# A change to a kernel

A Trainium2 kernel in raw Bass. Each change is traced through the code before it is run; then its result is given, and at the end why.

## The inputs

From the reference program:

~~~python
D_MODEL = 1024
BATCH = 1
SEQ = 512
DEPTH = 1
HEAD_DIM = 64
NSA_HEADS = 8
NSA_KV_HEADS = 2
NSA_REP = NSA_HEADS // NSA_KV_HEADS
CMP_LEN = 32
CMP_STRIDE = 16
CMP_HID = 256
SEL_LEN = 64
SEL_TOPN = 16
WINDOW = 512
SEL_FORCE = 1e4
MLA_HEADS = 8
Q_LORA = 256
KV_LORA = 128
QK_NOPE = 64
QK_ROPE = 32
V_DIM = 64
ROPE_THETA = 10000.0
N_BUCKETS = 32
MAX_DISTANCE = 2048
PEER_HEADS = 8
PEER_NKEYS = 128
PEER_EXPERTS = PEER_NKEYS * PEER_NKEYS
PEER_QDIM = 256
PEER_TOPK = 16
PEER_CHUNK = 128
Q_BLOCK = 128
EPS = 1e-6
NEG = -1e30
NSA_WIDTH = NSA_HEADS * HEAD_DIM
MLA_WIDTH = MLA_HEADS * V_DIM
KV_WIDTH = NSA_KV_HEADS * HEAD_DIM
IN_SIZES = (NSA_WIDTH,) + (KV_WIDTH,) * 6 + (3 * NSA_HEADS, Q_LORA, KV_LORA, QK_ROPE)
IN_TOTAL = NSA_WIDTH + 6 * KV_WIDTH + 3 * NSA_HEADS + Q_LORA + KV_LORA + QK_ROPE
kernel_name = "hymba_nsa_mla_peer_block"
_drawn_inputs = setup_inputs
def setup_inputs(seed: int = 0) -> dict:
    key = jax.random.key(seed)
    k = jax.random.split(key, 26)
    L = DEPTH
    def nrm(kk, shape, scale):
        return jax.random.normal(kk, shape, jnp.float32) * scale
    def gain(kk, shape):
        return 1.0 + 0.05 * jax.random.normal(kk, shape, jnp.float32)
    positions = (jnp.arange(SEQ, dtype=jnp.int32)[None, :]
                 + jax.random.randint(k[1], (BATCH, 1), 0, 4096, dtype=jnp.int32))
    return {
        "x": nrm(k[0], (BATCH, SEQ, D_MODEL), 1.0),
        "positions": positions,
        "norm1_g": gain(k[2], (L, D_MODEL)),
        "w_in": nrm(k[3], (L, D_MODEL, IN_TOTAL), D_MODEL ** -0.5),
        "cmp_pos": nrm(k[4], (L, CMP_LEN, HEAD_DIM), 0.1),
        "cmp_k_w1": nrm(k[5], (L, CMP_LEN * HEAD_DIM, CMP_HID), (CMP_LEN * HEAD_DIM) ** -0.5),
        "cmp_k_w2": nrm(k[6], (L, CMP_HID, HEAD_DIM), CMP_HID ** -0.5),
        "cmp_v_w1": nrm(k[7], (L, CMP_LEN * HEAD_DIM, CMP_HID), (CMP_LEN * HEAD_DIM) ** -0.5),
        "cmp_v_w2": nrm(k[8], (L, CMP_HID, HEAD_DIM), CMP_HID ** -0.5),
        "t5_bias": nrm(k[9], (N_BUCKETS, NSA_HEADS), 0.5),
        "q_norm_g": gain(k[10], (L, Q_LORA)),
        "w_q_up": nrm(k[11], (L, Q_LORA, MLA_HEADS * (QK_NOPE + QK_ROPE)), Q_LORA ** -0.5),
        "kv_norm_g": gain(k[12], (L, KV_LORA)),
        "w_kv_up": nrm(k[13], (L, KV_LORA, MLA_HEADS * (QK_NOPE + V_DIM)), KV_LORA ** -0.5),
        "grp_norm_nsa": gain(k[14], (L, NSA_WIDTH)),
        "grp_norm_mla": gain(k[15], (L, MLA_WIDTH)),
        "w_out": nrm(k[16], (L, NSA_WIDTH + MLA_WIDTH, D_MODEL), (NSA_WIDTH + MLA_WIDTH) ** -0.5),
        "norm2_g": gain(k[17], (L, D_MODEL)),
        "peer_wq": nrm(k[18], (L, D_MODEL, PEER_HEADS * PEER_QDIM), D_MODEL ** -0.5),
        "peer_keys1": nrm(k[19], (L, PEER_NKEYS, PEER_QDIM // 2), (PEER_QDIM // 2) ** -0.5),
        "peer_keys2": nrm(k[20], (L, PEER_NKEYS, PEER_QDIM // 2), (PEER_QDIM // 2) ** -0.5),
        "peer_u": nrm(k[21], (L, PEER_EXPERTS, D_MODEL), D_MODEL ** -0.5),
        "peer_v": nrm(k[22], (L, PEER_EXPERTS, D_MODEL), PEER_HEADS ** -0.5),
        "final_g": gain(k[23], (D_MODEL,)),
    }
def setup_inputs(seed=0):
    import zlib
    import numpy as np
    out = dict(_drawn_inputs(seed))
    spreads = {}
    factors = {}
    for name, (base, spread) in spreads.items():
        noise = np.random.default_rng([zlib.crc32(name.encode()), seed]).standard_normal(out[name].shape)
        drawn = base * np.exp(spread * noise) if base else spread * noise
        out[name] = jnp.asarray(drawn.astype(out[name].dtype))
    for name, factor in factors.items():
        out[name] = (out[name] * factor).astype(out[name].dtype)
    return out
~~~

## The kernel

This version passes the check below. Parts that the changes do not touch are left out, as marked.

~~~python
from contextlib import ExitStack
import numpy as np
import concourse.bass as bass
from concourse import mybir
F32 = mybir.dt.float32
F32R = mybir.dt.float32r
BF16 = mybir.dt.bfloat16
I32 = mybir.dt.int32
U32 = mybir.dt.uint32
ALU = mybir.AluOpType
ACT = mybir.ActivationFunctionType
X = mybir.AxisListType.X
P = 128
D = 1024
S = 512
QT = S // P
KD = D // P
DH = 64
# ... lines 19 to 33 left out
R_CQ, R_CKV, R_VS, R_VW, R_KR, R_G = 0, 256, 384, 512, 640, 672
# ... lines 35 to 39 left out
NKEYS = 128
TOPK = 16
PH = 8
GT = QT - 1
DT = GT * P
SLOTS = PH * TOPK
# ... lines 46 to 52 left out
class Region:
    def __init__(self, nc, start, end):
        self.nc, self.at, self.end = nc, start, end
    def take(self, name, shape, dt=F32):
        size = int(np.prod(shape[1:])) * (2 if dt == BF16 else 4)
        tensor = self.nc.alloc_sbuf_tensor_at(name, shape, dt, offset=self.at)
        self.at += (size + 31) // 32 * 32
        assert self.at <= self.end, (name, self.at, self.end)
        return tensor
# ... lines 62 to 69 left out
def project(nc, io, m, psum):
    with ExitStack() as ctx:
        sb = m.scratch().take
        m.spent = []
        def sem(name):
            m.spent.append(ctx.enter_context(nc.semaphore(name)))
            return m.spent[-1]
# ... lines 77 to 190 left out
        def _(act):
# ... lines 192 to 196 left out
            def split(i):
                w = ROW_W if i < C0 else D
                act.wait_ge(w_in[i % 2], 16 * (i // 2 + 1))
                if i >= 2:
                    act.wait_ge(tile_mm, i - 1)
                act.activation(w_hi[:, i % 2, 0:w], w_raw[:, i % 2, 0:w], ACT.Copy).then_inc(whi_ok, 1)
# ... lines 203 to 277 left out
        def _(dve):
# ... lines 279 to 283 left out
            def split(i):
                w = ROW_W if i < C0 else D
                dve.wait_ge(whi_ok, i + 1)
                dve.tensor_tensor(w_lo[:, i % 2, 0:w], w_raw[:, i % 2, 0:w], w_hi[:, i % 2, 0:w].bitcast(F32),
                                  ALU.subtract).then_inc(wlo_ok, 1)
            dve.memset(t5x[BUCKETS:BUCKETS + 1, :], NEG).then_inc(neg_ok, 1)
            for t in range(QT):
# ... lines 291 to 295 left out
                dve.tensor_scalar(stat[:, 1, t:t + 1], stat[:, 0, t:t + 1], 1.0 / D, EPS, ALU.mult, ALU.add).then_inc(x_var, 1)
# ... lines 297 to 300 left out
                dve.tensor_scalar(scale[:, t, :], m.eye[:, :], stat[:, 3, t:t + 1], None, ALU.mult).then_inc(x_dg, 1)
# ... lines 302 to 304 left out
            for k in range(KD):
                dve.wait_ge(hhi_ok, k + 1)
                dve.scalar_tensor_tensor(out=h_lo[:, k, :], in0=psum[:, k, :], scalar=g1[:, k:k + 1],
                                         in1=h_hi[:, k, :].bitcast(F32), op0=ALU.mult, op1=ALU.subtract).then_inc(h_ok, 1)
# ... lines 309 to 314 left out
            def angles():
# ... lines 316 to 320 left out
                dve.tensor_scalar(turns[:, 0, :], a, 1 / (2 * np.pi), None, ALU.mult).then_inc(step, 1)
# ... lines 322 to 332 left out
            def norms():
# ... lines 334 to 336 left out
                for t in range(QT):
                    dve.tensor_scalar(lat[:, t, 0:256], m.rows[:, t, R_CQ:R_CKV], m.lstat[:, 2, t:t + 1], None, ALU.mult)
                    dve.tensor_scalar(lat[:, t, 256:384], m.rows[:, t, R_CKV:R_VS], m.lstat[:, 2, QT + t:QT + t + 1],
                                      None, ALU.mult).then_inc(lat_ok, 1)
            def rotate_keys():
# ... lines 342 to 344 left out
                for n, (xx, tt) in enumerate(((k1, cos), (k2, sin), (k1, sin), (k2, cos))):
                    dve.tensor_tensor(kpart[:, n], xx, tt, ALU.mult).then_inc(step, 1)
# ... lines 347 to 350 left out
            def rotate_queries(t):
# ... lines 352 to 355 left out
                for n, (xx, tt) in enumerate(((q1, cos_t), (q2, sin_t), (q1, sin_t), (q2, cos_t))):
                    dve.tensor_tensor(part[:, n, t], xx, tt, ALU.mult).then_inc(step, 1)
# ... lines 358 to 362 left out
            def blocks():
                dve.wait_ge(pair_ok, 128)
                for c in range(2):
                    for g in range(GROUPS):
                        raw = pairs[:, c, g, :]
                        raw = bass.AP(tensor=raw.tensor, offset=raw.offset,
# ... lines 369 to 371 left out
            for j in range(N_COLS):
                if j % 2 == 1:
# ... lines 374 to 377 left out
                    else:
                        dve.tensor_scalar(m.qT[:, j - C_Q, :], psum[:, j, :], NSA_SCALE, None, ALU.mult).then_inc(cols_v, 1)
# ... lines 380 to 431 left out
        def _(pe):
# ... lines 433 to 447 left out
            for k in range(KD):
                pe.wait_ge(wlo_ok, k + 1)
                for t in range(QT):
                    ts = slice(t * P, (t + 1) * P)
                    for b, (lo, hi) in enumerate(((0, S), (S, ROW_W))):
                        for n, (h, w) in enumerate(((h_hi, w_hi), (h_hi, w_lo), (h_lo, w_hi))):
                            mm = pe.matmul(psum[:, 2 * t + b, 0:hi - lo], h[:, k, ts], w[:, k % 2, lo:hi],
                                           start=(k == 0 and n == 0), stop=(k == KD - 1 and n == 2),
                                           skip_group_check=True)
# ... lines 457 to 459 left out
            for j in range(N_COLS):
# ... lines 461 to 464 left out
                hi = w_hi[:, i % 2, :].rearrange("p (k n) -> p k n", k=KD)
                lo = w_lo[:, i % 2, :].rearrange("p (k n) -> p k n", k=KD)
                product3(pe, psum[:, j, :], hi, lo, h_hi, h_lo).then_inc(tile_mm, 1)
# ... lines 468 to 537 left out
def attend(nc, io, m, psum):
# ... lines 539 to 548 left out
    with ExitStack() as ctx:
        sb = m.scratch().take
        def sem(name):
            return ctx.enter_context(nc.semaphore(name))
# ... lines 553 to 564 left out
        t_mm, t_v, t_a, v_mm = sem("t_mm"), sem("t_v"), sem("t_a"), sem("v_mm")
# ... lines 566 to 581 left out
        def copy_out(eng, u):
            i, b, g = units[u]
            eng.wait_ge(t_mm, u + 1)
# ... lines 585 to 596 left out
            else:
                nc.scalar.activation(dst, src, ACT.Copy).then_inc(t_a, 1)
# ... lines 599 to 605 left out
        def _(pe):
# ... lines 607 to 624 left out
            def turn(u):
# ... lines 626 to 636 left out
                mm.then_inc(t_mm, 1)
            def values(u):
# ... lines 639 to 654 left out
                for n in range(i + 1):
                    for k, h in enumerate(heads):
                        if b < 3:
                            lo = (R_VS, R_VW)[b - 1] + h // half * DH
# ... lines 659 to 675 left out
        def _(act):
            for s in range(n_units + DRAIN + 1):
                if s < n_units:
                    i, b, h = units[s]
                    act.wait_ge(s_in, s + 1)
                    if s >= RING:
                        act.wait_ge(t_mm, s - RING + 1)
# ... lines 683 to 690 left out
                if s > DRAIN and s - DRAIN - 1 in finish:
# ... lines 692 to 697 left out
                    act.activation(m.o_hi[:, 4 * c:4 * c + 4, i * P:(i + 1) * P],
                                   og[:, o % 2, :].rearrange("p (k n) -> p k n", k=4), ACT.Copy).then_inc(ohi_ok, 1)
# ... lines 700 to 716 left out
        def _(dve):
# ... lines 718 to 722 left out
            def factor(u):
                i, b, h = units[u]
                dve.wait_ge(e_ok, u + 1)
                gate = m.gate[:, i, :].rearrange("p (h b) -> p b h", b=3)
# ... lines 727 to 735 left out
                if u >= RING:
                    dve.wait_ge(t_mm, u - RING + 1)
# ... lines 738 to 741 left out
            dve.tensor_scalar(gate0, gate0, m.seen[:, 0:1], None, ALU.mult).then_inc(seen_ok, 1)
            dve.wait_ge(seen_ok, 1)
            for s in range(n_units + DRAIN + 1):
                if s < n_units:
# ... lines 746 to 751 left out
                    if b == 0:
# ... lines 753 to 758 left out
                        dve.tensor_tensor(out, out, top[:, s, :].unsqueeze(2).to_broadcast([P, 4, N_CMP]),
                                          ALU.subtract).then_inc(s_in, 1)
# ... lines 761 to 782 left out
def output(nc, io, m, psum):
    with ExitStack() as ctx:
        sb = m.scratch().take
        def sem(name):
            return ctx.enter_context(nc.semaphore(name))
# ... lines 788 to 799 left out
        y_sq, y_var, y_std, y_rs, y_dg, yT_mm, hi_ok, lo_ok = (
            sem("y_sq"), sem("y_var"), sem("y_std"), sem("y_rs"), sem("y_dg"), sem("yT_mm"), sem("hi_ok"), sem("lo_ok"))
# ... lines 802 to 804 left out
        def _(sp):
# ... lines 806 to 812 left out
            for t in range(QT):
                sp.wait_ge(y_ok, 2 * QT + 2 * t + 2)
                sp.dma_start(io.x2.rearrange("(t p) d -> t p d", p=P)[t], m.x[:, t, :]).then_inc(x2_out, 16)
# ... lines 816 to 820 left out
        def _(act):
            def split(k):
                act.wait_ge(m.wo_in[k % 2], 16 * (k // 2 + 1))
                act.activation(w_hi[:, k, :], m.wo_raw[:, k % 2, :], ACT.Copy).then_inc(wh_ok, 1)
# ... lines 825 to 837 left out
            for c in range(2):
                act.wait_ge(m.wq_in[c], 16)
                act.activation(m.wq_hi[:, c].rearrange("p k n -> p (k n)"), m.wq_raw[:, c].rearrange("p k n -> p (k n)"),
                               ACT.Copy).then_inc(m.wqhi_ok, 1)
            for k in range(KD):
                act.wait_ge(yT_mm, k + 1)
                act.activation(m.h_hi[:, k, :], psum[:, k, :], ACT.Copy, scale=m.gain[:, 1, k:k + 1]).then_inc(hi_ok, 1)
        @block.vector
        def _(dve):
            def split(k):
                dve.wait_ge(wh_ok, k + 1)
                dve.tensor_tensor(w_lo[:, k, :], m.wo_raw[:, k % 2, :], w_hi[:, k, :].bitcast(F32), ALU.subtract
                                  ).then_inc(wl_ok, 1)
            split(0)
            dve.wait_ge(g_mm, 1)
            dve.tensor_scalar(stat[:, 1, :], psum[:, 7, 0:2 * QT], 1.0 / NSA_W, EPS, ALU.mult, ALU.add).then_inc(g_var, 1)
# ... lines 854 to 859 left out
            for c in range(2):
                for j, (t, b) in enumerate(banks):
# ... lines 862 to 865 left out
                    dve.scalar_tensor_tensor(out=xs, in0=psum[:, j, :], scalar=stat[:, 3, 2 * t + c:2 * t + c + 1],
                                             in1=xs, op0=ALU.mult, op1=ALU.add).then_inc(y_ok, 1)
# ... lines 868 to 877 left out
            dve.scalar_tensor_tensor(out=m.h_tok[:, :], in0=m.x[:, GT, :], scalar=stat2[:, 3, GT:GT + 1],
                                     in1=g2_row[:, :], op0=ALU.mult, op1=ALU.mult).then_inc(m.htok_ok, 1)
# ... lines 880 to 884 left out
            for k in range(KD):
                dve.wait_ge(hi_ok, k + 1)
                dve.scalar_tensor_tensor(out=m.h_lo[:, k, :], in0=psum[:, k, :], scalar=m.gain[:, 1, k:k + 1],
                                         in1=m.h_hi[:, k, :].bitcast(F32), op0=ALU.mult, op1=ALU.subtract
                                         ).then_inc(lo_ok, 1)
        @block.tensor
        def _(pe):
            def product(j, k, start, stop):
                t, b = banks[j]
                ts, bs = slice(t * P, (t + 1) * P), slice(b * S, (b + 1) * S)
                for n, (o, w) in enumerate(((m.o_hi, w_hi), (m.o_hi, w_lo), (m.o_lo, w_hi))):
                    mm = pe.matmul(psum[:, j, :], o[:, k, ts], w[:, k, bs],
                                   start=(start and n == 0), stop=(stop and n == 2), skip_group_check=True)
                return mm
# ... lines 899 to 932 left out
def peer_score(m, t, h, c):
    part, at = {GT: (m.ps_early, 0), 0: (m.ps_early, 1), 1: (m.ps_late, 0), 2: (m.ps_late, 1)}[t]
# ... lines 935 to 985 left out
def peer_scores(nc, io, m, psum):
    with ExitStack() as ctx:
        def sem(name):
            return ctx.enter_context(nc.semaphore(name))
        raw, keys = m.wq_raw, m.keys
        hi = m.wq_hi
        lo = m.wq_lo
        qp = m.qp
        keys_in, raw_in = m.keys_in, m.wq_in
        hi_ok, lo_ok = m.wqhi_ok, m.wqlo_ok
# ... lines 996 to 1005 left out
        def _(sp):
            for c in range(2):
                sp.dma_start(m.u_raw[:, c], io.uT[c]).then_inc(m.u_in[c], 16)
            with sp.Fori(1, rounds) as h:
                for c in range(2):
                    sp.wait_ge(lo_ok, 2 * h - 1 + c)
# ... lines 1012 to 1014 left out
        def _(act):
            def split(h, c):
                act.wait_ge(raw_in[c], 16 * h + 16)
                act.activation(hi[:, c].rearrange("p k n -> p (k n)"), raw[:, c].rearrange("p k n -> p (k n)"),
                               ACT.Copy).then_inc(hi_ok, 1)
            def queries(h, c):
                act.wait_ge(q_mm, 2 * h + 1 + c)
                act.activation(qp[:, c, :], psum[:, c, :], ACT.Copy).then_inc(q_ok, 1)
# ... lines 1023 to 1029 left out
        def _(dve):
            def split(h, c):
                dve.wait_ge(hi_ok, 2 * h + 1 + c)
                dve.tensor_tensor(lo[:, c].rearrange("p k n -> p (k n)"), raw[:, c].rearrange("p k n -> p (k n)"),
                                  hi[:, c].rearrange("p k n -> p (k n)").bitcast(F32), ALU.subtract).then_inc(lo_ok, 1)
# ... lines 1035 to 1051 left out
        def _(pe):
            def turn(h, first):
                for c in range(2):
                    pe.wait_ge(lo_ok, 2 * h + 1 + c)
                    if not first:
                        pe.wait_ge(q_ok, 2 * h - 1 + c)
                    product3(pe, psum[:, c, :], hi[:, c], lo[:, c], m.h_hi, m.h_lo).then_inc(q_mm, 1)
# ... lines 1059 to 1070 left out
N_TILES = NKEYS
ROUNDS = N_TILES // 2
QUAD = 4
CHUNK = P
CHUNKS = DT // CHUNK
QUADS = CHUNK // QUAD
U_BUFS = 4
U_RING = 7
V_RING = 5
ORDER = (0, 2, 1)
WHOLE = 56
PART = 32
# ... lines 1083 to 1089 stand in the diff
def quad_tile(q):
    if q < SPARSER:
        return FIRST_QUAD + q * (DENSER - FIRST_QUAD) // SPARSER
    return DENSER + (q - SPARSER) // 2
TURN_AT = tuple(quad_tile(ch * QUADS) - 1 for ch in range(CHUNKS))
DOTS_AT = ((TURN_AT[0], EARLY_DOTS), (WHOLE, 78), (ROUTED_AT[1], 82), (DENSER, SLOTS))
# ... lines 1096 to 1099 left out
def quads_of(i):
    return [q for q in range(CHUNKS * QUADS) if quad_tile(q) == i]
# ... lines 1102 to 1116 left out
def experts(nc, io, m, psum):
    with ExitStack() as ctx:
        sb = m.scratch().take
        def sem(name):
            return ctx.enter_context(nc.semaphore(name))
        hi = sb("u_hi", [P, 2, KD, P], F32R)
        lo = sb("u_lo", [P, 2, KD, P], F32R)
# ... lines 1124 to 1126 left out
        lo_ok = sem("ulo_ok")
        a_out, w_out = m.a_out, m.w_out
        r_step, routed_ok, g_exp, g_norm, slot_mm, slots_ok = (
            sem("r_step"), sem("routed_ok"), sem("g_exp"), sem("g_norm"), sem("slot_mm"), sem("slots_ok"))
        hot_ok, is1_ok, w_mm, w_ok = sem("hot_ok"), sem("is1_ok"), sem("w_mm"), sem("w_ok")
        iota_ok = sem("iota_ok")
        eid_ok, dot_ok, sact_ok, coef_ok = sem("eid_ok"), sem("dot_ok"), sem("sact_ok"), sem("coef_ok")
        ug_in = [sem(f"ug_in{k}") for k in range(U_RING)]
        block = ctx.enter_context(nc.Block())
        own = slice(SLOTS, 2 * SLOTS)
        def raw(i):
# ... lines 1138 to 1140 left out
        def _(sp):
            def load(i):
# ... lines 1143 to 1145 left out
                elif j is not None:
                    sp.wait_ge(lo_ok, j - WHOLE + 1)
                sp.dma_start(raw(i), io.uT[i]).then_inc(raw_in[u_buf(i)], 16)
            def store(i):
                sp.wait_ge(a_ok, i + 1)
                sp.dma_start(io.acts[i], act_out[:, i % 2, :]).then_inc(a_out[i % 2], 16)
            load(2)
            for i in range(N_TILES):
                if i + 3 < N_TILES:
                    load(i + 3)
                if i == N_TILES - 2:
                    for c in range(2):
                        sp.wait_ge(lo_ok, N_TILES - 6 + c - WHOLE + 1)
                        sp.dma_start(m.v_first[:, c, :, DT:S],
                                     io.v[c * P:(c + 1) * P, :].rearrange("p (k n) -> p k n", k=KD)
                                     ).then_inc(m.v_in[c], 16)
                        sp.wait_ge(a_out[c], 16)
                        sp.wait_ge(dot_ok, SLOTS)
                        sp.dma_start(m.acts_in[:, c, :], io.acts[c]).then_inc(m.a_in[c], 16)
                    for part in range(PARTS):
# ... lines 1166 to 1171 stand in the diff
                      allow_small_or_imprecise_dtypes=True).then_inc(iota_ok, 1)
            pool.iota(m.iota_pairs[:, :, :], pattern=[[2, NKEYS // 2], [1, 2]], base=0, channel_multiplier=0,
                      allow_small_or_imprecise_dtypes=True).then_inc(iota_ok, 1)
            pool.wait_ge(eid_ok, 1)
            for s in range(SLOTS):
                k = s % U_RING
                if s >= U_RING:
                    pool.wait_ge(dot_ok, s - U_RING + 1)
# ... lines 1180 to 1183 left out
        def _(act):
            def split(i):
                act.wait_ge(raw_in[u_buf(i)], 16 * u_loads(i))
                act.activation(hi[:, i % 2], raw(i), ACT.Copy).then_inc(hi_ok, 1)
            def gelu(i):
                c = i % 2
                if i >= 2:
                    act.wait_ge(a_out[c], 16 * (i // 2))
                act.activation(act_out[:, c, :], psum[:, c, 0:DT], ACT.Gelu).then_inc(a_ok, 1)
            def soften(n, first, count):
                act.wait_ge(routed_ok, n)
                cols = slice(first * SLOTS, (first + count) * SLOTS)
                act.activation(m.routed[:, 2, cols], m.routed[:, 2, cols], ACT.Exp).then_inc(g_exp, 1)
            def evict(q):
                ch, n = divmod(q, QUADS)
                act.wait_ge(w_mm, q + 1)
                part, j = divmod(n, PART_QUADS)
                if ch == 1 and j == 0:
                    act.wait_ge(w_out[part], 16)
                if ch == 2 and n == 2 * PART_QUADS:
                    act.wait_ge(dot_ok, SLOTS)
# ... lines 1205 to 1213 stand in the diff
                if i + 3 in TURN_AT[1:]:
                    soften(2 + TURN_AT.index(i + 3), 1, 1)
                for q in quads_of(i):
                    evict(q)
                    if q < QUADS and (q + 1) % PART_QUADS == 0:
# ... lines 1219 to 1226 stand in the diff
            link = chain.link
            def pick(part):
                cpos = m.cpos[:, :, :].rearrange("p h k -> p (h k)")
                cols = slice(part * SLOTS, (part + 1) * SLOTS)
                row, col = m.rcf[:, 0, :], m.rcf[:, 1, :]
                over, first, far, near = (m.decode[:, n, :] for n in range(4))
                dve.tensor_scalar(m.rc[:, 0, :], cpos, 3, None, ALU.logical_shift_right)
                dve.tensor_copy(m.wheref[:, :, :, :], m.where[:, :, :, :].rearrange("p c h k -> p c (h k)").unsqueeze(3
                                ).to_broadcast([P, 2, SLOTS, 2]))
                link(dve.tensor_scalar(m.rc[:, 1, :], cpos, 7, None, ALU.bitwise_and))
                link(dve.tensor_copy(m.rcf[:, :, :], m.rc[:, :, :]))
                dve.tensor_scalar(first, row, 1.0, 8.0, ALU.is_equal, ALU.mult)
                dve.tensor_scalar(far, row, -1.0, 0.0, ALU.add, ALU.max)
                link(dve.scalar_tensor_tensor(out=near, in0=row, scalar=8.0, in1=col, op0=ALU.mult, op1=ALU.add))
                link(dve.tensor_scalar(over, near, -float(WIDE_TO), 0.0, ALU.add, ALU.max))
                dve.tensor_tensor(m.rcb[:, 0, :], far, over, ALU.add)
                link(dve.tensor_tensor(near, col, over, ALU.subtract))
                link(dve.tensor_tensor(m.rcb[:, 1, :], near, first, ALU.add))
# ... lines 1245 to 1258 left out
                dve.tensor_tensor(m.routed[:, 2, cols].rearrange("p (h k) -> p h k", h=PH), m.ctop[:, :, :],
                                  m.ctop[:, :, 0:1].to_broadcast([P, PH, TOPK]), ALU.subtract).then_inc(routed_ok, 1)
# ... lines 1261 to 1266 left out
            def gate_rows(ch):
                dve.wait_ge(g_exp, ch + 1)
                normalise(1, m.routed[:, 2, own]).then_inc(g_norm, 1)
                if ch == 0:
                    link(normalise(0, m.sgate[:, :]))
            def slots(ch):
                dve.wait_ge(slot_mm, ch + 1)
                if ch:
                    dve.wait_ge(hot_ok, ch * QUADS)
# ... lines 1276 to 1289 left out
            def dot(s):
                k = s % U_RING
                dve.wait_ge(ug_in[k], 16 * (s // U_RING) + 16)
                dve.tensor_tensor_reduce(m.u_rows[:, k, :], m.u_rows[:, k, :], m.h_tok[:, :], 1.0, 0.0,
                                         ALU.mult, ALU.add, m.sdot[:, s:s + 1]).then_inc(dot_ok, 1)
            def rest(i):
                dve.wait_ge(hi_ok, i - WHOLE + 1)
                if i == WHOLE:
                    dve.wait_ge(a_mm, WHOLE)
                dve.tensor_tensor(lo[:, i % 2], raw(i), hi[:, i % 2].bitcast(F32), ALU.subtract).then_inc(lo_ok, 1)
# ... lines 1300 to 1330 left out
            for i in range(TURN_AT[0] - 1, N_TILES):
                if i >= WHOLE:
# ... lines 1333 to 1335 left out
                if i in TURN_AT:
                    slots(TURN_AT.index(i))
# ... lines 1338 to 1342 left out
                            pick(1)
                if i == TURN_AT[1] + 1:
                    pick(1)
                while i >= TURN_AT[0] and s < due(DOTS_AT, i):
                    dot(s)
                    s += 1
# ... lines 1349 to 1354 stand in the diff
        @block.tensor
        def _(pe):
            def tile(i):
                c = i % 2
                if i < WHOLE:
                    pe.wait_ge(raw_in[u_buf(i)], 16 * u_loads(i))
                else:
                    pe.wait_ge(lo_ok, i - WHOLE + 1)
                if i >= 2:
                    pe.wait_ge(a_ok, i - 1)
                if i < WHOLE:
                    for k in range(KD):
                        mm = pe.matmul(psum[:, c, 0:DT], raw(i)[:, k, :], m.h_raw[:, k, :], start=(k == 0), stop=(k == KD - 1))
                else:
                    mm = product3(pe, psum[:, c, 0:DT], hi[:, c], lo[:, c], m.h_hi[:, :, 0:DT], m.h_lo[:, :, 0:DT])
                mm.then_inc(a_mm, 1)
            def turn(ch):
# ... lines 1372 to 1374 left out
                for n in range(3):
                    mm = pe.transpose(psum[:, 4, n * P:(n + 1) * P], m.routed[:, n, own], m.eye[:, :])
                mm.then_inc(slot_mm, 1)
            def gates(q):
                if q >= 2:
                    pe.wait_ge(w_ok, q - 1)
# ... lines 1381 to 1386 left out
            pe.wait_ge(m.hraw_ok, 1)
            for i in range(N_TILES):
                if i in TURN_AT:
                    turn(TURN_AT.index(i))
                tile(i)
# ... lines 1392 to 1397 stand in the diff
    first = max(GROUP * g - 2, 0)
    return first, min(GROUP * g + 2, N_TILES) - first
def combine(nc, io, m, psum):
    with ExitStack() as ctx:
# ... lines 1402 to 1415 stand in the diff
        fg = early.take("final_gain", [P, D])
        gates = Region(nc, shared, early.at).take("gates", [P, 2, PARTS, GROUP, PART])
        v_rows = [early.take(f"v_rows{k}", [P, D]) for k in range(3)]
        v_rows += [sb(f"v_rows{k}", [P, D]) for k in range(3, V_RING)]
# ... lines 1420 to 1428 stand in the diff
            sem("tile_mm"), sem("f_add"), sem("f_sq"), sem("f_var"), sem("f_std"), sem("f_rs"), sem("f_ok"), sem("f_out"))
        rest_in, fg_in = sem("rest_in"), sem("fg_in")
        block = ctx.enter_context(nc.Block())
        order = [GT] + list(range(GT))
        x2_dram = io.x2.rearrange("(t p) d -> p t d", p=P)
        @block.sync
# ... lines 1435 to 1442 stand in the diff
                first, count = group_tiles(g)
                if g >= 3:
                    sp.wait_ge(wa_ok, sum(group_tiles(g - 2)))
                sp.dma_start(gates[:, g % 2, :, 0:count, :], gates_of(io, first, count)).then_inc(g_in[g % 2], 16)
            for c in range(2):
                sp.wait_ge(vlo_ok[c], 1)
            load_gates(1)
            sp.dma_start(x2[:, GT, :], x2_dram[:, GT, :]).then_inc(x2_in, 16)
            for c in range(2):
                sp.wait_ge(m.a_out[c], 16 * ROUNDS)
            for j in range(2, N_TILES):
# ... lines 1454 to 1461 stand in the diff
                sp.wait_ge(f_ok, i + 1)
                sp.dma_start(io.out.rearrange("(t p) d -> t p d", p=P)[t], x2[:, t, :]).then_inc(f_out, 16)
            sp.wait_ge(f_out, 16 * QT)
        @block.gpsimd
        def _(pool):
            def gather(s):
                k = s % V_RING
                if s >= V_RING:
                    pool.wait_ge(acc_ok, s - V_RING + 1)
# ... lines 1471 to 1473 left out
            for c in range(2):
                pool.wait_ge(vlo_ok[c], 1)
                pool.wait_ge(m.a_out[c], 16 * ROUNDS)
            for s in range(SLOTS):
                gather(s)
        @block.scalar
        def _(act):
            def split(r, c, first=False):
                act.wait_ge(v_in[c], 16 * r + 16)
                if first:
                    act.activation(hi[:, c, :].rearrange("p (k n) -> p k n", k=KD), m.v_first[:, c, :, DT:S],
                                   ACT.Copy).then_inc(vhi_ok, 1)
                else:
                    act.wait_ge(o_mm, 2 * r - 1 + c)
# ... lines 1488 to 1494 stand in the diff
                    split(r, c)
            for i, t in enumerate(order):
                act.wait_ge(f_add, i + 1)
                if i:
                    act.wait_ge(f_sq, i)
                else:
                    act.wait_ge(vlo_ok[0], ROUNDS)
                act.activation(junk, x2[:, t, :], ACT.Square, accum_out=stat[:, 0, t:t + 1]).then_inc(f_sq, 1)
                act.wait_ge(f_var, i + 1)
# ... lines 1504 to 1510 stand in the diff
                dve.wait_ge(g_in[g % 2], 16 * (g // 2) + 16)
                gate = m.gates_in[:, :, j, :] if g == 0 else gates[:, g % 2, :, j - group_tiles(g)[0], :]
# ... lines 1513 to 1523 stand in the diff
                                  hi[:, c, :].bitcast(F32).rearrange("p (k n) -> p k n", k=KD), ALU.subtract
                                  ).then_inc(vlo_ok[c], 1)
                dve.wait_ge(wahi_ok, j + 1)
                dve.tensor_tensor(wa_lo[:, c, :], wa[:, c, :], wa_hi[:, c, :].bitcast(F32), ALU.subtract
                                  ).then_inc(walo_ok, 1)
            def accumulate(s):
                k = s % V_RING
                dve.wait_ge(vg_in[k], 16 * (s // V_RING) + 16)
                if s:
                    dve.wait_ge(acc_ok, s)
                else:
# ... lines 1535 to 1546 stand in the diff
                xt = x2[:, t, :].rearrange("p (b n) -> p b n", b=2)
                dve.tensor_tensor(xt, psum[:, 2 * t:2 * t + 2, :], xt, ALU.add).then_inc(f_add, 1)
            for i, t in enumerate(order):
                if i + 1 < QT:
                    add(order[i + 1])
                dve.wait_ge(f_sq, i + 1)
                dve.tensor_scalar(stat[:, 1, t:t + 1], stat[:, 0, t:t + 1], 1.0 / D, EPS, ALU.mult, ALU.add
                                  ).then_inc(f_var, 1)
                dve.wait_ge(f_std, i + 1)
                dve.reciprocal(stat[:, 3, t:t + 1], stat[:, 2, t:t + 1]).then_inc(f_rs, 1)
                dve.wait_ge(f_rs, i + 1)
                dve.scalar_tensor_tensor(out=x2[:, t, :], in0=x2[:, t, :], scalar=stat[:, 3, t:t + 1], in1=fg[:, :],
# ... lines 1559 to 1585 stand in the diff
    base = (nc.sbuf_base + 63) // 64 * 64
    end = nc.sbuf_usable_end
    shared = base + 1 * KB + 64
    late = shared + 32 * KB
    rows = late + 16 * KB
    rest = rows + 16 * KB
    top = Region(nc, base, shared)
    m.eye = top.take("eye", [P, P])
    m.sgate = top.take("sgate", [P, SLOTS])
    m.early = lambda: Region(nc, shared, late)
    m.late = lambda: Region(nc, late, rows)
    m.x = Region(nc, rows, rest).take("x_rows", [P, QT, D])
    kept = Region(nc, rest, end)
# ... lines 1599 to 1606 left out
    m.gate = kept.take("gate", [P, QT, 3 * HEADS])
# ... lines 1608 to 1619 left out
    last = Region(nc, tail, end)
# ... lines 1621 to 1624 left out
    with ExitStack() as own:
        psum = own.enter_context(nc.psum_tensor("psum", [P, 8, S], F32))
        m.wq_in = [own.enter_context(nc.semaphore("wq_in0")), own.enter_context(nc.semaphore("wq_in1"))]
        m.u_in = [own.enter_context(nc.semaphore("u_in0")), own.enter_context(nc.semaphore("u_in1"))]
        m.keys_in = own.enter_context(nc.semaphore("keys_in"))
        m.gain_in = own.enter_context(nc.semaphore("gain_in"))
        m.wo_in = [own.enter_context(nc.semaphore("wo_in0")), own.enter_context(nc.semaphore("wo_in1"))]
        m.b_out, m.b_rep = own.enter_context(nc.semaphore("b_out")), own.enter_context(nc.semaphore("b_rep"))
        m.b_tile, m.pair_ok = own.enter_context(nc.semaphore("b_tile")), own.enter_context(nc.semaphore("pair_ok"))
        m.scratch = lambda: Region(nc, kept.at, end)
# ... lines 1635 to 1638 left out
        m.scratch = lambda: Region(nc, attend_free, tail)
# ... lines 1640 to 1644 left out
        m.v_first = m.early().take("v_first", [P, 2, KD, S])
        dense_at = late
        after = late + 2 * NKEYS * CHUNK * 4
        first = Region(nc, after, tail)
# ... lines 1649 to 1652 left out
        m.htok_ok = own.enter_context(nc.semaphore("htok_ok"))
        m.scratch = lambda: Region(nc, rest, after)
# ... lines 1655 to 1659 left out
        m.wqhi_ok = own.enter_context(nc.semaphore("wqhi_ok"))
        m.wqlo_ok = own.enter_context(nc.semaphore("wqlo_ok"))
        output(nc, io, m, psum)
        m.dense = Region(nc, dense_at, after).take("dense", [P, 2, PARTS, NKEYS, PART])
        before = Region(nc, dense_at, dense_at + 32 * KB)
# ... lines 1665 to 1686 left out
        u_at = end // 32 * 32 - 8 * KB
        act_bytes, h_bytes = 2 * DT * 4, KD * DT * 4
        m.u_raw = Region(nc, u_at, end).take("u_raw", [P, 2, KD, P])
        m.hraw_ok = own.enter_context(nc.semaphore("hraw_ok"))
        m.h_raw = Region(nc, u_at - act_bytes - h_bytes, u_at - act_bytes).take("h_raw", [P, KD, DT])
        assert first.at <= u_at - act_bytes - h_bytes
        peer_scores(nc, io, m, psum)
        slots = Region(nc, work, u_at)
        m.eid = slots.take("eid", [P, SLOTS], U32)
        m.sdot = slots.take("sdot", [P, SLOTS])
        m.sact = m.sdot
        m.coef = m.sdot
        kept_to = slots.at
        m.slot_key = slots.take("slot_key", [P, 2, CHUNK, 2], BF16)
        m.slot_gate = slots.take("slot_gate", [P, 3, CHUNK, 2], BF16)
        m.iota_pairs = slots.take("iota_pairs", [P, NKEYS // 2, 2], BF16)
        m.is1 = slots.take("is1", [P, 2, QUAD, NKEYS], BF16)
        m.hot2 = slots.take("hot2", [P, 2, QUAD, NKEYS], BF16)
        m.hot1 = slots.take("hot1", [P, 2, 3, QUAD, NKEYS], BF16)
        ahead = Region(nc, after, work)
        m.acts_in = ahead.take("acts_in", [P, 2, DT])
        m.gates_in = ahead.take("gates_in", [P, PARTS, 2, PART])
        m.a_out = [own.enter_context(nc.semaphore("a_out0")), own.enter_context(nc.semaphore("a_out1"))]
        m.w_out = [own.enter_context(nc.semaphore(f"w_out{part}")) for part in range(PARTS)]
# ... lines 1711 to 1720 stand in the diff
    d = np.maximum(dist, 1).astype(np.float32)
    exact = BUCKETS // 2
    large = exact + (np.log(d / exact) / np.float32(np.log(2048 / exact)) * (BUCKETS - exact)).astype(np.int32)
    bucket = np.where(dist < exact, np.maximum(dist, 0), np.minimum(large, BUCKETS - 1))
    bucket = np.where(dist < 0, BUCKETS, bucket)
    return (np.arange(BUCKETS + 1)[:, None] == bucket[None, :]).astype(np.float32)
def layout(inputs):
# ... lines 1728 to 1737 left out
    cuts = np.split(a["w_in"][0], np.cumsum(sizes)[:-1], axis=1)
# ... lines 1739 to 1770 left out
class Dram:
    def __init__(self, nc, arrays):
        def given(name):
            a = arrays[name]
            return nc.dram_tensor(name, a.shape, mybir.dt.from_np(a.dtype), kind="ExternalInput").ap()
        def scratch(name, shape):
# ... lines 1777 to 1803 left out
        self.x2 = scratch("x2", (S, D))
        self.acts = scratch("acts", (NKEYS, P, DT))
# ... lines 1806 to 1815 left out
~~~

## The check

Each version is built for the chip and then run in the instruction-level simulator with its race detector on. The run must end, and the outputs must be finite and agree with the reference within bounds. A version can fail by a data race, a semaphore race, a deadlock, NaN or inf, wrong values, a read of memory that it has not written, or a refusal by the build. The simulator fills memory that was never written with NaN and refuses most reads of bytes that still belong to an earlier tile.

## Change 1, to the kernel above

~~~diff
--- before.py
+++ after.py
@@ -1083,7 +1083,7 @@
 PARTS = CHUNK // PART
 PART_QUADS = PART // QUAD
 FIRST_QUAD = 17
-DENSER = 108
+DENSER = 106
 SPARSER = 56
 EARLY_DOTS = 6
 ROUTED_AT = (42, 67)
@@ -1166,6 +1166,12 @@
                         sp.wait_ge(w_out[part], 16)
                     sp.dma_start(m.gates_in[:, :, :, :], gates_of(io, 0, 2)).then_inc(m.g_in[0], 16)
                 store(i)
+            for c in range(2):
+                sp.wait_ge(lo_ok, N_TILES - 2 + c - WHOLE + 1)
+                sp.dma_start(m.u_raw[:, c], io.v[(2 + c) * P:(3 + c) * P, :].rearrange("p (k n) -> p k n", k=KD)
+                             ).then_inc(m.v_in[c], 16)
+            sp.wait_ge(m.wa_ok, 1)
+            sp.dma_start(m.acts_in[:, 0, :], io.acts[2]).then_inc(m.a_in[0], 16)
         @block.gpsimd
         def _(pool):
             pool.iota(m.iota[:, :, :], pattern=[[1, TOPK], [0, TOPK]], base=0, channel_multiplier=0,
@@ -1205,9 +1211,17 @@
                 act.activation(m.dense[:, chunk_at(ORDER[ch]), part, :, j * QUAD:(j + 1) * QUAD].rearrange("p a t -> p t a"),
                                psum[:, 2 + q % 2, :].rearrange("p (t a) -> p t a", t=QUAD), ACT.Copy).then_inc(w_ok, 1)
             for i in range(N_TILES):
+                if i == N_TILES - 1:
+                    act.wait_ge(m.wa_ok, 1)
+                    act.activation(m.wa_hi[:, 0, :], m.wa[:, 0, :], ACT.Copy).then_inc(m.wahi_ok, 1)
+                    act.wait_ge(dot_ok, SLOTS)
+                    act.activation(m.sact[:, :], m.sdot[:, :], ACT.Gelu).then_inc(sact_ok, 1)
                 act.wait_ge(a_mm, i + 1)
                 if WHOLE - 2 <= i < N_TILES - 2:
                     split(i + 2)
+                if i == N_TILES - 2:
+                    act.wait_ge(m.v_in[0], 16)
+                    act.activation(hi[:, 0], m.v_first[:, 0, :, DT:S], ACT.Copy).then_inc(m.vhi_ok, 1)
                 gelu(i)
                 if i == TURN_AT[0] - 3:
                     soften(2, 0, 2)
@@ -1219,8 +1233,6 @@
                         part = q // PART_QUADS
                         act.wait_ge(w_ok, q + 1)
                         act.dma_start(io.gates[part], m.dense[:, chunk_at(ORDER[0]), part]).then_inc(w_out[part], 16)
-            act.wait_ge(dot_ok, SLOTS)
-            act.activation(m.sact[:, :], m.sdot[:, :], ACT.Gelu).then_inc(sact_ok, 1)
         @block.vector
         def _(dve):
             chain = Chain(dve, r_step, m.pause)
@@ -1349,6 +1361,16 @@
                 if i + 1 in TURN_AT:
                     gate_rows(TURN_AT.index(i + 1))
             assert s == SLOTS and step == [PAIRS * ROUTE_STEPS] * 2
+            dve.wait_ge(m.vhi_ok, 1)
+            dve.tensor_tensor(lo[:, 0], m.v_first[:, 0, :, DT:S], hi[:, 0].bitcast(F32), ALU.subtract).then_inc(m.vlo_ok[0], 1)
+            dve.wait_ge(w_ok, CHUNKS * QUADS)
+            dve.wait_ge(m.a_in[0], 16)
+            dve.wait_ge(m.g_in[0], 16)
+            weigh(dve, m, 0, m.gates_in[:, :, 0, :]).then_inc(m.wa_ok, 1)
+            dve.wait_ge(m.wahi_ok, 1)
+            dve.wait_ge(a_out[0], 16 * ROUNDS)
+            dve.tensor_tensor(m.wa_lo[:, 0, :], m.wa[:, 0, :], m.wa_hi[:, 0, :].bitcast(F32), ALU.subtract
+                              ).then_inc(m.walo_ok, 1)
             dve.wait_ge(sact_ok, 1)
             dve.tensor_tensor(m.coef[:, :], m.sact[:, :], m.sgate[:, :], ALU.mult).then_inc(coef_ok, 1)
             dve.wait_ge(coef_ok, 1)
@@ -1392,6 +1414,14 @@
                 for q in quads_of(i):
                     gates(q)
 GROUP = 4
+X2_AT = (N_TILES // 4, N_TILES // 2, 3 * N_TILES // 4)
+def weigh(dve, m, j, gate):
+    c = j % 2
+    dve.tensor_tensor(m.wa[:, c, 0:CHUNK].rearrange("p (q t) -> p q t", t=PART),
+                      m.acts_in[:, c, 0:CHUNK].rearrange("p (q t) -> p q t", t=PART), gate, ALU.mult)
+    return dve.tensor_tensor(m.wa[:, c, CHUNK:DT].rearrange("p (o q t) -> p o q t", o=2, t=PART),
+                             m.acts_in[:, c, CHUNK:DT].rearrange("p (o q t) -> p o q t", o=2, t=PART),
+                             m.dense[:, :, :, j, :], ALU.mult)
 def group_of(j):
     return (j + 2) // GROUP
 def group_tiles(g):
@@ -1402,14 +1432,10 @@
         sb = m.scratch().take
         def sem(name):
             return ctx.enter_context(nc.semaphore(name))
-        hi = sb("v_hi", [P, 2, D], F32R)
-        lo = sb("v_lo", [P, 2, D], F32R)
+        hi, lo, raw = m.v_hi, m.v_lo, m.v_raw
         acts = m.acts_in
-        wa = sb("wa", [P, 2, DT])
-        wa_hi = sb("wa_hi", [P, 2, DT], F32R)
-        wa_lo = sb("wa_lo", [P, 2, DT], F32R)
+        wa, wa_hi, wa_lo = m.wa, m.wa_hi, m.wa_lo
         stat = sb("fstat", [P, 4, QT])
-        raw = sb("v_raw", [P, 2, D])
         early = m.early()
         x2 = early.take("x2_back", [P, QT, D])
         shared = early.at
@@ -1420,9 +1446,8 @@
         junk = raw[:, 0, :]
         v_in, x2_in = m.v_in, sem("x2_in")
         a_in, g_in = m.a_in, m.g_in
-        vhi_ok, wa_ok, wahi_ok, walo_ok, o_mm = (
-            sem("vhi_ok"), sem("wa_ok"), sem("wahi_ok"), sem("walo_ok"), sem("o2_mm"))
-        vlo_ok = [sem("vlo_ok0"), sem("vlo_ok1")]
+        vhi_ok, wa_ok, wahi_ok, walo_ok, vlo_ok = m.vhi_ok, m.wa_ok, m.wahi_ok, m.walo_ok, m.vlo_ok
+        o_mm = sem("o2_mm")
         vg_in = [sem(f"vg_in{k}") for k in range(V_RING)]
         acc_ok = sem("acc_ok")
         t_mm, f_add, f_sq, f_var, f_std, f_rs, f_ok, f_out = (
@@ -1435,8 +1460,11 @@
         def _(sp):
             def load(j):
                 c = j % 2
-                sp.wait_ge(vlo_ok[c], j // 2)
-                sp.dma_start(raw[:, c, :], io.v[j * P:(j + 1) * P, :]).then_inc(v_in[c], 16)
+                if j >= 4:
+                    sp.wait_ge(vlo_ok[c], j // 2)
+                    sp.dma_start(raw[:, c, :], io.v[j * P:(j + 1) * P, :]).then_inc(v_in[c], 16)
+                if j == 2:
+                    return
                 sp.wait_ge(wa_ok, j - 1)
                 sp.dma_start(acts[:, c, :], io.acts[j]).then_inc(a_in[c], 16)
             def load_gates(g):
@@ -1454,8 +1482,9 @@
                 load(j)
                 if j % GROUP == 0:
                     load_gates(j // GROUP + 1)
-                if j == N_TILES // 2:
-                    sp.dma_start(x2[:, 0:GT, :], x2_dram[:, 0:GT, :]).then_inc(rest_in, 16)
+                if j in X2_AT:
+                    t = X2_AT.index(j)
+                    sp.dma_start(x2[:, t, :], x2_dram[:, t, :]).then_inc(rest_in, 16)
             sp.wait_ge(wa_ok, N_TILES)
             sp.dma_start(fg[:, :], io.final_g.partition_broadcast(P)).then_inc(fg_in, 16)
             for i, t in enumerate(order):
@@ -1488,7 +1517,6 @@
                     act.activation(hi[:, c, :], raw[:, c, :], ACT.Copy).then_inc(vhi_ok, 1)
                 act.wait_ge(wa_ok, 2 * r + 1 + c)
                 act.activation(wa_hi[:, c, :], wa[:, c, :], ACT.Copy).then_inc(wahi_ok, 1)
-            split(0, 0, True)
             split(0, 1, True)
             with act.Fori(1, ROUNDS) as r:
                 for c in range(2):
@@ -1504,7 +1532,7 @@
                 act.activation(stat[:, 2, t:t + 1], stat[:, 1, t:t + 1], ACT.Sqrt).then_inc(f_std, 1)
         @block.vector
         def _(dve):
-            def weigh(j):
+            def ready(j):
                 c = j % 2
                 g = group_of(j)
                 dve.wait_ge(a_in[c], 16 * (j // 2) + 16)
@@ -1513,11 +1541,7 @@
                 if j >= 2:
                     dve.wait_ge(walo_ok, j - 1)
                     dve.wait_ge(wahi_ok, j - 1)
-                dve.tensor_tensor(wa[:, c, 0:CHUNK].rearrange("p (q t) -> p q t", t=PART),
-                                  acts[:, c, 0:CHUNK].rearrange("p (q t) -> p q t", t=PART), gate, ALU.mult)
-                dve.tensor_tensor(wa[:, c, CHUNK:DT].rearrange("p (o q t) -> p o q t", o=2, t=PART),
-                                  acts[:, c, CHUNK:DT].rearrange("p (o q t) -> p o q t", o=2, t=PART),
-                                  m.dense[:, :, :, j, :], ALU.mult).then_inc(wa_ok, 1)
+                weigh(dve, m, j, gate).then_inc(wa_ok, 1)
                 dve.wait_ge(vhi_ok, j + 1)
                 src = m.v_first[:, c, :, DT:S] if j < 2 else raw[:, c, :].rearrange("p (k n) -> p k n", k=KD)
                 dve.tensor_tensor(lo[:, c, :].rearrange("p (k n) -> p k n", k=KD), src,
@@ -1535,12 +1559,11 @@
                     dve.wait_ge(x2_in, 16)
                 return dve.scalar_tensor_tensor(out=x2[:, GT, :], in0=v_rows[k][:, :], scalar=m.coef[:, s:s + 1],
                                                 in1=x2[:, GT, :], op0=ALU.mult, op1=ALU.add)
-            for j in range(N_TILES):
-                weigh(j)
-                if j:
-                    accumulate(j - 1).then_inc(acc_ok, 1)
+            for j in range(1, N_TILES):
+                ready(j)
+                accumulate(j - 1).then_inc(acc_ok, 1)
             accumulate(SLOTS - 1).then_inc(f_add, 1)
-            dve.wait_ge(rest_in, 16)
+            dve.wait_ge(rest_in, 16 * GT)
             dve.wait_ge(fg_in, 16)
             def add(t):
                 dve.wait_ge(t_mm, t + 1)
@@ -1559,27 +1582,35 @@
                                          op0=ALU.mult, op1=ALU.mult).then_inc(f_ok, 1)
         @block.tensor
         def _(pe):
-            def tile(r, c, first=False, last=False):
+            def product(c, t, first=False, last=False):
+                ts = slice(t * P, (t + 1) * P)
+                for b in range(2):
+                    bs = slice(b * S, (b + 1) * S)
+                    for n, (w, v) in enumerate(((wa_hi, hi), (wa_hi, lo), (wa_lo, hi))):
+                        mm = pe.matmul(psum[:, 2 * t + b, :], w[:, c, ts], v[:, c, bs],
+                                       start=(first and n == 0), stop=(last and n == 2), skip_group_check=True)
+                return mm
+            def given(r, c):
                 pe.wait_ge(vlo_ok[c], r + 1)
                 pe.wait_ge(walo_ok, 2 * r + 1 + c)
+            def tile(r, c, first=False):
+                given(r, c)
                 for t in range(GT):
-                    ts = slice(t * P, (t + 1) * P)
-                    for b in range(2):
-                        bs = slice(b * S, (b + 1) * S)
-                        for n, (w, v) in enumerate(((wa_hi, hi), (wa_hi, lo), (wa_lo, hi))):
-                            mm = pe.matmul(psum[:, 2 * t + b, :], w[:, c, ts], v[:, c, bs],
-                                           start=(first and n == 0), stop=(last and n == 2), skip_group_check=True)
-                    if last:
-                        mm.then_inc(t_mm, 1)
-                if not last:
-                    mm.then_inc(o_mm, 1)
+                    mm = product(c, t, first)
+                mm.then_inc(o_mm, 1)
             tile(0, 0, first=True)
             tile(0, 1)
             with pe.Fori(1, ROUNDS - 1) as r:
                 for c in range(2):
                     tile(r, c)
-            tile(ROUNDS - 1, 0)
-            tile(ROUNDS - 1, 1, last=True)
+            given(ROUNDS - 1, 0)
+            product(0, 0)
+            product(0, 1)
+            given(ROUNDS - 1, 1)
+            product(1, 0, last=True).then_inc(t_mm, 1)
+            product(0, 2)
+            product(1, 1, last=True).then_inc(t_mm, 1)
+            product(1, 2, last=True).then_inc(t_mm, 1)
 def hymba_peer_layer(nc, io):
     KB = 1024
     m = Memory()
@@ -1711,10 +1742,22 @@
         m.a_in = [own.enter_context(nc.semaphore("a_in0")), own.enter_context(nc.semaphore("a_in1"))]
         m.g_in = [own.enter_context(nc.semaphore("g_in0")), own.enter_context(nc.semaphore("g_in1"))]
         m.v_in = [own.enter_context(nc.semaphore("v_in0")), own.enter_context(nc.semaphore("v_in1"))]
-        assert slots.at <= u_at - act_bytes - 16 * KB
-        m.scratch = lambda: Region(nc, u_at - act_bytes - 16 * KB, u_at)
+        split_at = u_at - act_bytes - 16 * KB
+        assert slots.at <= split_at
+        split = Region(nc, split_at, u_at - act_bytes)
+        m.v_hi = split.take("v_hi", [P, 2, D], F32R)
+        m.v_lo = split.take("v_lo", [P, 2, D], F32R)
+        m.v_raw = Region(nc, u_at, end).take("v_raw", [P, 2, D])
+        weighed = Region(nc, kept_to, split_at)
+        m.wa = weighed.take("wa", [P, 2, DT])
+        m.wa_hi = weighed.take("wa_hi", [P, 2, DT], F32R)
+        m.wa_lo = Region(nc, u_at - act_bytes, u_at).take("wa_lo", [P, 2, DT], F32R)
+        m.vhi_ok, m.wa_ok = own.enter_context(nc.semaphore("vhi_ok")), own.enter_context(nc.semaphore("wa_ok"))
+        m.wahi_ok, m.walo_ok = own.enter_context(nc.semaphore("wahi_ok")), own.enter_context(nc.semaphore("walo_ok"))
+        m.vlo_ok = [own.enter_context(nc.semaphore("vlo_ok0")), own.enter_context(nc.semaphore("vlo_ok1"))]
+        m.scratch = lambda: Region(nc, split_at, u_at)
         experts(nc, io, m, psum)
-        m.scratch = lambda: Region(nc, kept_to, end)
+        m.scratch = lambda: Region(nc, weighed.at, split_at)
         combine(nc, io, m, psum)
 def bucket_onehot():
     dist = S - 1 - np.arange(BIAS_L)
~~~

### Trace

1. Hunks in order.
- `DENSER` 108→106 moves `quad_tile`, `TURN_AT`, `DOTS_AT`.
- SP in `experts` adds loads of v tiles 2, 3 into `m.u_raw` (`v_in[0]`, `v_in[1]`), and `acts[2]` into `acts_in[:,0]` (`a_in[0]`).
- ACT adds `wa_hi[:,0]`, an earlier `sact`, and a v tile 0 split into `hi[:,0]`.
- DVE adds `lo[:,0]`, the first `weigh`, and `wa_lo[:,0]`.
- `combine` takes shared tensors and semaphores, skips loads for j=2, 3, splits the x2 load in three, starts DVE at j=1, drops `split(0, 0, True)`, and reorders the last PE products.
- The layout places `v_hi`, `v_lo`, `v_raw`, `wa`, `wa_hi`, `wa_lo` before `experts`.

2. Are all 96 quads evicted early enough? q=95 gives 106+39//2=125, where the old value was 127. DVE's `wait_ge(w_ok, CHUNKS * QUADS)` wants 96, and ACT issues the 96th eviction at i=125, ahead of its i=127 wait on `wa_ok`. `TURN_AT` becomes (16, 66, 109). `pick(1)` now comes at i=67, equal to `ROUTED_AT[1]`. The printed order places it after lines 1338-1342, but the routing steps themselves are left out. Slot transposes at 66 precede `slots(1)`, which waits `slot_mm` 2 before that pick. Nothing printed breaks.

3. Can the engines block one another at the tail? ACT at 125 splits tile 127. At 126 it waits `a_mm` 127 and `v_in[0]` 16, writes `hi[:,0]`, then runs gelu(126). SP at 126 issues the v_first, acts and gates loads, then store(126). DVE leaves its loop after `rest(127)`, gets `vhi_ok` 1, `w_ok` 96, `a_in[0]` 16, `g_in[0]` 16, and raises `wa_ok`. ACT at 127 then writes `wa_hi`, does `sact`, and runs gelu(127) after `a_mm` 128. PE tile 127 needs `lo_ok` 72 and `a_ok` 126, both earlier. DVE's `a_out[0]` 1024 is 64 even stores, the last being tile 126. There is no cycle.

4. Do the new writes land on live bytes? `hi[:,0]` was last read by PE for tile 126, and `act.wait_ge(a_mm, i + 1)` gives 127. `lo[:,0]` follows through `vhi_ok`. `wa` plus `wa_hi` take 6144 bytes from `kept_to`, over `slot_key`, `slot_gate`, `iota_pairs`, `is1` (4864 bytes) and part of `hot2`. Their readers serve the quads, so `w_ok` 96 covers PE's reads, while the other readers sit in left-out lines. `wa_lo[:,0]` occupies the first 1536 bytes of the act_out space; the placement of `act_out` is left out, and the `act_bytes` gap fits it. The wait on all even stores covers that half, while gelu(127) uses the other.

5. Is `acts[2]` in DRAM when SP reads it? SP itself waited `a_out[0]` only for 16. Yet store(127) needed `a_ok` 128, and gelu(126) waited `a_out[0]` 16*63. The second even store had landed. `wait_ge(m.wa_ok, 1)` covers the overwrite of `acts_in[:,0]`. It also proves that `a_in[0]` had reached 16 before its second DMA was issued.

6. Loads into `m.u_raw`: SP waits `lo_ok` 126+c-56+1, that is 71 and 72. Each `lo` waited for its `hi`, and PE reads only hi and lo for those tiles, so the raw bytes are dead for tiles of matching parity. The exact `u_buf` map is left out.

7. What of the counts on `v_in`? For c=0, the first DMA fills `v_first[:,0]`, and ACT waits `v_in[0]` 16 at i=126. SP's second DMA comes after store(127), whose `a_ok` 128 comes from a gelu that follows that wait. The first has therefore landed before the second is issued.

8. The same question for c=1. At i=126 SP issues the `v_first[:,1]` load with `.then_inc(m.v_in[c], 16)`. After the loop it waits `lo_ok` 72 and issues the `u_raw[:,1]` load, again +16 on `v_in[1]`. Does anything between them prove the first landed? SP waits `a_out[1]`, `dot_ok`, `w_out`, `a_ok`, `lo_ok`, none raised by a reader of `v_first[:,1]`. ACT's added wait on `v_in` is `m.v_in[0]` only, and DVE waits `a_in[0]` and `g_in[0]`. The first wait on `v_in[1]` is `split(0, 1, True)` in `combine`: `act.wait_ge(v_in[c], 16 * r + 16)`, value 16, which comes after both issues.

9. Could queue order help? Both are issued by SP. The Trainium skill page "DMA: Bandwidth & Descriptors" says that DMAs of one queue are not ordered in completion, and that with two in flight on one semaphore a wait can be met by parts of the later one. So, if both were in flight, 16 could be reached out of 32 increments while part of `v_first[:,1]` is missing, and ACT would then copy stale bytes into `hi[:,1]`. Formerly `sp.wait_ge(vlo_ok[c], j // 2)` stood before the second load, so tile 1 was consumed first. The diff keeps that wait only for `j >= 4`, and its counterpart in `experts` checks `lo_ok`, the u tiles' semaphore. Block exit lies after both issues and cannot separate them.

10. Remaining `combine` waits. `split(1,c)` wants `v_in[c]` 32, right with two loads. `load(3)` waits `wa_ok` 2, then `a_in[1]` reaches 32. `load(4)` waits `vlo_ok[0]` 2. x2 loads at j=32, 64, 96 all count on `rest_in`, and the only wait is 48, their total. They land over `v_first`, already dead after both `vlo_ok` waits.

11. PE tail: `o_mm` reaches 126 from rounds 0 to 62, and ACT's largest wait is 2*63-1+1=126. Each t ends with `product(1, t, last=True)` after `product(0, t)`, and `t_mm` rises in t order, matching `t_mm, t + 1`. Start flags fall only in `tile(0, 0, first=True)`, once per bank.

12. Space in `combine` scratch: 64 bytes for `fstat` plus 8192 for two `v_rows`, starting 6144 past `kept_to`, gives 14400. The printed slot tensors show at least 13056 up to `split_at`; the total needs `work`, which is left out. No verdict rests on it.

13. Weighing: the new early consumers are ordered for parity 0, and the tail has no deadlock. The remaining fault is likely on `v_in[1]`: two DMAs with no wait on `v_in[1]` between them, and a wait for 16 after both. That would be visible in the ordering whichever values come out, and values would probably be right in a simulation where the first load lands early. The forecast is a semaphore race at `split(0, 1, True)`, with the main doubt being whether the detector treats two loads from one queue as ordered.

Verdict before the run: it fails with a semaphore race (chance of passing: 27 in 100).

### Result

The version read memory that it had not written, or went out of bounds.

~~~text
RuntimeError: Attempt to read data for sbuf tensor v_hi_5320 (id: 127) accessed memory that's potentially conflicting with
  - u_hi_5326 (line 58, 
~~~

## Trying a fix

The message, cut after the name of the conflicting tile, says that a read of `v_hi_5320` met bytes that still belong to `u_hi_5326`. `m.v_hi` starts at `split_at`; so does the `u_hi` that `experts` takes first from `Region(nc, split_at, u_at)`. The added `act.activation(hi[:, 0], m.v_first...)` writes v tile 0 through `u_hi`, and `combine` reads it as `m.v_hi`. The added `lo[:, 0]` does the same to `m.v_lo`, and the added loads fill `m.u_raw` where `combine` reads `m.v_raw`. The repair must write each through the tile that is read later; addresses and timing already match. The writers are the place to change, because u tiles still need the old names. Step 8's separate doubt on `v_in[1]` also gets a wait for 16 before its second load.

~~~diff
--- before.py
+++ after.py
@@ -1169,6 +1169,6 @@
             for c in range(2):
                 sp.wait_ge(lo_ok, N_TILES - 2 + c - WHOLE + 1)
-                sp.dma_start(m.u_raw[:, c], io.v[(2 + c) * P:(3 + c) * P, :].rearrange("p (k n) -> p k n", k=KD)
-                             ).then_inc(m.v_in[c], 16)
+                sp.wait_ge(m.v_in[c], 16)
+                sp.dma_start(m.v_raw[:, c, :], io.v[(2 + c) * P:(3 + c) * P, :]).then_inc(m.v_in[c], 16)
             sp.wait_ge(m.wa_ok, 1)
             sp.dma_start(m.acts_in[:, 0, :], io.acts[2]).then_inc(m.a_in[0], 16)
@@ -1222,5 +1222,6 @@
                 if i == N_TILES - 2:
                     act.wait_ge(m.v_in[0], 16)
-                    act.activation(hi[:, 0], m.v_first[:, 0, :, DT:S], ACT.Copy).then_inc(m.vhi_ok, 1)
+                    act.activation(m.v_hi[:, 0, :].rearrange("p (k n) -> p k n", k=KD), m.v_first[:, 0, :, DT:S],
+                                   ACT.Copy).then_inc(m.vhi_ok, 1)
                 gelu(i)
                 if i == TURN_AT[0] - 3:
@@ -1363,5 +1364,7 @@
             assert s == SLOTS and step == [PAIRS * ROUTE_STEPS] * 2
             dve.wait_ge(m.vhi_ok, 1)
-            dve.tensor_tensor(lo[:, 0], m.v_first[:, 0, :, DT:S], hi[:, 0].bitcast(F32), ALU.subtract).then_inc(m.vlo_ok[0], 1)
+            dve.tensor_tensor(m.v_lo[:, 0, :].rearrange("p (k n) -> p k n", k=KD), m.v_first[:, 0, :, DT:S],
+                              m.v_hi[:, 0, :].bitcast(F32).rearrange("p (k n) -> p k n", k=KD), ALU.subtract
+                              ).then_inc(m.vlo_ok[0], 1)
             dve.wait_ge(w_ok, CHUNKS * QUADS)
             dve.wait_ge(m.a_in[0], 16)
~~~

The high part, the low part and the raw rows are now written and read under one name each, at unchanged addresses. The new SP wait orders the second load on each `v_in` after the first one's 16 increments, and the first load needs nothing later, so no cycle arises. The remaining risks are a raw buffer still live under the left-out `u_buf`, an overlap check coarser than bytes while tile 127 still reads `u_hi`, or a hidden fault in the tail. A pass is likely. Chance of passing: 80 in 100.

The patched version failed with a data race.

~~~text
RaceCondition: Single-core race (core 0)
WRITE(wa_lo_5325) without proper synchronization with prior op READ(act_out_5328) that updates a_out1 to 1024, but this WRITE only waited on a_out1 >= 1008. The prior op is SDMA packets on HWDGE queue of SP (qSPDynamicHW) engines 0,1,2,3,4,5,6,7,8,9,10,11,12,13,14,15 (#323 on engine 0).
Prior Instruction I-5852 :  SP DMACopy wait:S[a_ok]>=128 out=[dt.float32@acts_set+6242304:[[384, 128], [1, 384]]] in=[dt.float32@act_out_5328_set+384:[[768, 128], [1, 384]]] queue=qSPDynamicHW mode=Copy oob_is_err=True cce_op=AluOpType.bypass single_packet=False ant_dge_precooked=True  update:S[a_out1]+=16
[cut]
~~~

### A second try, on top of the first

The first try closed its fault: the refused read of `v_hi` is gone, and a race it hid shows. The message, cut after the prior instruction, sets a write of `wa_lo_5325` against the DMA that reads `act_out` at offset 384, which is `DT`, so half 1, into `acts` at 6242304 = 127 * 128 * 384: `store(127)`, released by `a_ok` 128. It brings `a_out1` to 1024; the write knows only 1008, the `16 * (i // 2)` of gelu(127). The change laid `m.wa_lo` on the `act_bytes` space, and DVE waits for `a_out[0]` alone, so half 0 is safe while j=1 in `combine` writes half 1 unguarded. SP and Pool wait there for both counts; DVE does not. DVE needs `m.a_out[1]` at `16 * ROUNDS` before `ready(1)`, ahead of all half-1 writes.

~~~diff
--- before.py
+++ after.py
@@ -1563,4 +1563,5 @@
                 return dve.scalar_tensor_tensor(out=x2[:, GT, :], in0=v_rows[k][:, :], scalar=m.coef[:, s:s + 1],
                                                 in1=x2[:, GT, :], op0=ALU.mult, op1=ALU.add)
+            dve.wait_ge(m.a_out[1], 16 * ROUNDS)
             for j in range(1, N_TILES):
                 ready(j)
~~~

The 64 odd stores raise `a_out[1]` to exactly 1024, so the new wait proves that `store(127)` has read its half before DVE writes `wa_lo[:, 1]`. All of those stores are issued in `experts` and none needs anything from `combine`, so no deadlock follows. What remains is another overlap the race hid: slot tensors under `wa` and `v_rows`, or PSUM bank 1 between gelu(127) and the first product, which likely rests on the block's end. A pass is more likely than not. Chance of passing: 83 in 100.

The patched version passed the check.

The passing run bears out both faults as named. In the last patch the wait sits ahead of all of `ready(1)`, so it also holds back `wa[:, 1]` and `lo[:, 1]`; directly before the `wa_lo` write at j=1 would be enough. By step 7 the earlier wait on `v_in` is redundant for c=0. No run tested the `v_lo` and `v_raw` hunks alone, and the patched version was not run on a chip.

## Why change 1 failed

The deciding rule of the first fault comes from the check: for most reads, bytes last written under one tensor may not be read under another. Before the change `split(0, 0, True)` wrote the half through the name that `combine` reads. The renamed tiles keep their addresses, so a chip would read the same values either way.

The second fault is a real hazard on a chip: a write must be ordered after a DMA that still reads its bytes, here by a wait for its full count. The end of `experts` did not order that DMA before DVE's write. Before the change `wa_lo` was taken fifth from `kept_to` and ended 25600 bytes past it. The printed slot tensors take 13056 bytes and `v_hi` and `v_lo` 16384, so the `act_bytes` space starts at least 29440 past `kept_to`: the two did not meet.

The trace in hindsight. Step 4 left out two checks. It asked "Do the new writes land on live bytes?" and closed `hi[:,0]` with `a_mm` 127, without comparing the name in `sb("u_hi", ...)` with `hi, lo, raw = m.v_hi, m.v_lo, m.v_raw`. Step 6 did the same with `m.u_raw`.

Step 4 also stopped at half 0 of `wa_lo`. It noted that gelu(127) uses the other half, but did not ask which DMA reads that half afterwards, or what DVE has waited for when it writes there at j=1.

Steps 8 and 9 found two DMAs on `v_in[1]` with no wait on `v_in[1]` between them. By the DMA page, partial increments of both could satisfy the wait for 16 on a chip if both were in flight, and the patched version adds a wait between the two. The first run stopped on the tensor name, and both tries had the wait. Step 13 was wrong to call `v_in[1]` "the remaining fault".

To carry over. When work moves into an earlier phase whose tensors alias the later phase's bytes, check that each later read has a write under the same tensor name, and check that the writes to both halves of a reused buffer wait for the DMA still reading them.
